# A change to a kernel

A Trainium2 kernel in Tile. Each change is traced through the code before it is run; then its result is given, and at the end why.

## The inputs

From the reference program:

~~~python
D_MODEL = 2048
BATCH = 1
SEQ = 512
DEPTH = 1
DEC_BATCH = 8
DEC_SEQ = 1
PAST_LEN = 4096
PAGE_SIZE = 128
MIX_WIDTH = D_MODEL
DN_WIDTH = MIX_WIDTH // 2
DN_HEADS = 8
DN_HEAD_DIM = DN_WIDTH // DN_HEADS
CONV_W = 4
CHUNK = 64
POOL_WIDTH = MIX_WIDTH - DN_WIDTH
POOL_WINDOWS = (2, 4, 8, 16)
N_POOL_GROUPS = len(POOL_WINDOWS)
POOL_GROUP = POOL_WIDTH // N_POOL_GROUPS
POOL_BUF = max(POOL_WINDOWS) - 1
D_FF = -(-8 * D_MODEL // (3 * 256)) * 256
IN_COLS = 4 * DN_WIDTH + 2 * DN_HEADS + POOL_WIDTH
EPS = 1e-6
kernel_name = "hymba_gdn_pool_decoder_step"
_drawn_inputs = setup_inputs
def setup_inputs(seed: int = 0) -> dict:
    key = jax.random.key(seed)
    ks = jax.random.split(key, 20)
    f32 = jnp.float32
    def nrm(k, shape, scale):
        return jax.random.normal(k, shape, f32) * scale
    x_prompt = nrm(ks[0], (BATCH, SEQ, D_MODEL), 1.0)
    x_sample = nrm(ks[1], (DEC_BATCH, DEC_SEQ, D_MODEL), 1.0)
    state_delta = nrm(ks[2], (DEPTH, DEC_BATCH, DN_HEADS, DN_HEAD_DIM, DN_HEAD_DIM), DN_HEAD_DIM ** -0.5)
    state_conv = nrm(ks[3], (DEPTH, DEC_BATCH, CONV_W - 1, 3 * DN_WIDTH), 1.0)
    state_pool = nrm(ks[4], (DEPTH, DEC_BATCH, POOL_BUF, POOL_WIDTH), 1.0)
    norm_mix = 1.0 + nrm(ks[5], (DEPTH, D_MODEL), 0.02)
    w_in = nrm(ks[6], (DEPTH, D_MODEL, IN_COLS), D_MODEL ** -0.5)
    conv_w = nrm(ks[7], (DEPTH, CONV_W, 3 * DN_WIDTH), CONV_W ** -0.5)
    a_log = jnp.log(jax.random.uniform(ks[8], (DEPTH, DN_HEADS), f32, 1.0, 16.0))
    dt = jnp.exp(jax.random.uniform(ks[9], (DEPTH, DN_HEADS), f32, math.log(1e-3), math.log(1e-1)))
    dt_bias = dt + jnp.log(-jnp.expm1(-dt))
    dn_norm = 1.0 + nrm(ks[10], (DEPTH, DN_HEAD_DIM), 0.02)
    w_pool = nrm(ks[11], (DEPTH, N_POOL_GROUPS, POOL_GROUP, POOL_GROUP), POOL_GROUP ** -0.5)
    pool_scale = 1.0 + nrm(ks[12], (DEPTH, POOL_WIDTH), 0.1)
    w_out = nrm(ks[13], (DEPTH, MIX_WIDTH, D_MODEL), (2 * DEPTH * MIX_WIDTH) ** -0.5)
    norm_ffn = 1.0 + nrm(ks[14], (DEPTH, D_MODEL), 0.02)
    w_gate_up = nrm(ks[15], (DEPTH, D_MODEL, 2 * D_FF), D_MODEL ** -0.5)
    w_down = nrm(ks[16], (DEPTH, D_FF, D_MODEL), (2 * DEPTH * D_FF) ** -0.5)
    norm_final = 1.0 + nrm(ks[17], (D_MODEL,), 0.02)
    return {"x_prompt": x_prompt, "x_sample": x_sample,
            "state_delta": state_delta, "state_conv": state_conv, "state_pool": state_pool,
            "norm_mix": norm_mix, "w_in": w_in, "conv_w": conv_w, "a_log": a_log,
            "dt_bias": dt_bias, "dn_norm": dn_norm, "w_pool": w_pool, "pool_scale": pool_scale,
            "w_out": w_out, "norm_ffn": norm_ffn, "w_gate_up": w_gate_up, "w_down": w_down,
            "norm_final": norm_final}
def setup_inputs(seed=0):
    import zlib
    import numpy as np
    out = dict(_drawn_inputs(seed))
    spreads = {}
    factors = {'dn_norm': 8.0, 'norm_ffn': 5.457, 'norm_final': 2.816}
    for name, (base, spread) in spreads.items():
        noise = np.random.default_rng([zlib.crc32(name.encode()), seed]).standard_normal(out[name].shape)
        drawn = base * np.exp(spread * noise) if base else spread * noise
        out[name] = __import__('jax').numpy.asarray(drawn.astype(out[name].dtype))
    for name, factor in factors.items():
        out[name] = (out[name] * factor).astype(out[name].dtype)
    return out
~~~

## The kernel

This version passes the check below. Parts that the changes do not touch are left out, as marked.

~~~python
from contextlib import ExitStack
import concourse.bass as bass
import concourse.tile as tile
from concourse import mybir
from concourse._compat import with_exitstack
from concourse.masks import make_identity
F32 = mybir.dt.float32
F32R = mybir.dt.float32r
I32 = mybir.dt.int32
AF = mybir.ActivationFunctionType
ALU = mybir.AluOpType
AX = mybir.AxisListType
PSUM = bass.MemoryType.PSUM
DRAM = bass.MemoryType.DRAM
P = 128
D = 2048
KT = D // P
NB = 8
SEQ = 512
NTOK = NB + SEQ
H = 8
NCH = 4
FF = 5632
FT = FF // P
EPS = 1e-6
POOLBUF = 15
CHUNKS = ((0, 264), (264, 520))
HALF = NTOK // 2
FP = FT // 2
SIZES = (7, 7, 8)
HG = 8
BUFS = {
# ... lines 33 to 35 left out
SKEW = 3
AHEAD = 2000
class Weave:
    def __init__(self):
        self.tracks, self.wait, self.now = ([], []), [0, 0], 0
    def add(self, task, track=0, delay=0):
        self.tracks[track].append((task, self.now + delay))
    def step(self):
        self.now += 1
        for i, tasks in enumerate(self.tracks):
            self.wait[i] -= 1
            while tasks and self.wait[i] <= 0 and self.now >= tasks[0][1]:
                n = next(tasks[0][0], None)
                if n is None:
                    tasks.pop(0)
                else:
                    self.wait[i] = n
    def finish(self, track):
        while self.tracks[track]:
            self.step()
@with_exitstack
def decoder_kernel(ctx, tc, x_prompt, x_sample, state_delta, state_conv, state_pool, norm_mix, w_in,
# ... lines 58 to 61 left out
    te, act, dve, pool, sp = nc.tensor, nc.scalar, nc.vector, nc.gpsimd, nc.sync
    const = ctx.enter_context(tc.tile_pool(name="const", bufs=1))
    dram = ctx.enter_context(tc.tile_pool(name="dram", bufs=1, space=DRAM))
    ps_mm = ctx.enter_context(tc.tile_pool(name="ps_mm", bufs=3, space=PSUM))
    ps_dn = ctx.enter_context(tc.tile_pool(name="ps_dn", bufs=5, space=PSUM))
    wpl = ctx.enter_context(tc.tile_pool(name="wpl", bufs=3))
    xs_ = ExitStack()
    xpl = xs_.enter_context(tc.tile_pool(name="xpl", bufs=1))
    mpl = ctx.enter_context(tc.tile_pool(name="mpl", bufs=1, side="right"))
    c1s = ExitStack()
    c1 = c1s.enter_context(tc.tile_pool(name="c1", bufs=1, side="right"))
    def pst():
        return ps_dn.tile([P, 512], F32, tag="dn", name="dn")
    ident = const.tile([P, P], F32, name="ident")
    make_identity(nc, ident)
    ones = const.tile([P, P], F32, name="ones")
    pool.memset(ones, 1.0)
    triu = c1.tile([P, P], F32, name="triu")
    pool.affine_select(out=triu, in_=ones, compare_op=ALU.is_ge, fill=0.0, base=0,
                       pattern=[[1, P]], channel_multiplier=-1)
    stril = c1.tile([P, P], F32, name="stril")
    pool.affine_select(out=stril, in_=ones, compare_op=ALU.is_gt, fill=0.0, base=0,
                       pattern=[[-1, P]], channel_multiplier=1)
    mneg = c1.tile([P, P], F32, name="mneg")
# ... lines 86 to 88 left out
    striu = c1.tile([P, P], F32, name="striu")
    pool.affine_select(out=striu, in_=ones, compare_op=ALU.is_gt, fill=0.0, base=0,
                       pattern=[[1, P]], channel_multiplier=-1)
    i32 = c1.tile([P, 32], F32, name="i32")
    s32 = c1.tile([P, 32], F32, name="s32")
# ... lines 94 to 97 left out
    mhalf = const.tile([P, 8], F32, name="mhalf")
    pool.memset(mhalf, -0.5)
    epst = const.tile([P, 1], F32, name="epst")
    pool.memset(epst, EPS)
    xh = xpl.tile([P, KT, NTOK], F32R, name="xh")
    xl = xpl.tile([P, KT, NTOK], F32R, name="xl")
    mixa = mpl.tile([P, 8, NTOK], F32, name="mixa")
    mixb = mpl.tile([P, 8, NTOK], F32, name="mixb")
    mix = [mixa[:, k, :] for k in range(8)] + [mixb[:, k, :] for k in range(8)]
    xhk = [xh[:, k, :] for k in range(KT)]
    xlk = [xl[:, k, :] for k in range(KT)]
    xs_d = dram.tile([KT, P, NTOK], F32, name="xs_d")
    h_d = dram.tile([KT, P, NTOK], F32, name="h_d")
    a_d = dram.tile([FP, P, 8, HALF], F32, name="a_d")
    weave = Weave()
    def granule(view, k0, n, mcols, parts=None):
        raw = wpl.tile([P, HG * P], F32, tag="raw", name="raw")
        hi = wpl.tile([P, HG * P], F32R, tag="hi", name="hi")
        lo = wpl.tile([P, HG * P], F32R, tag="lo", name="lo")
        f = n * mcols
        def load():
            sp.dma_start(raw[:, :f].rearrange("p (k c) -> p k c", k=n), view[:, k0:k0 + n, :])
        def cut(eng):
            if eng is act:
                act.copy(hi[:, :f], raw[:, :f])
            else:
                dve.tensor_tensor(lo[:, :f], raw[:, :f], hi[:, :f].bitcast(F32), op=ALU.subtract)
# ... lines 125 to 131 left out
        return (hi[:, :f].rearrange("p (k c) -> p k c", k=n),
                lo[:, :f].rearrange("p (k c) -> p k c", k=n))
    def weights(view, K, parts=None):
        ng = -(-K // HG)
        sizes = [K // ng + (1 if i < K % ng else 0) for i in range(ng)]
        out = []
        k0 = 0
        for n in sizes:
            hi, lo = granule(view, k0, n, P, parts)
            for j in range(n):
                out.append((hi[:, j, :], lo[:, j, :]))
            k0 += n
        return out
    def accumulators():
        return [ps_mm.tile([P, c1 - c0], F32, tag="mm", name="mm") for c0, c1 in CHUNKS]
    def step(acc, w, hi, lo, ci, k):
        c0, c1 = CHUNKS[ci]
        wh, wl = w[k]
        te.matmul(acc[ci], wh, hi[k][:, c0:c1], start=(k == 0), stop=False)
        te.matmul(acc[ci], wh, lo[k][:, c0:c1], start=False, stop=False)
        te.matmul(acc[ci], wl, hi[k][:, c0:c1], start=False, stop=(k == len(w) - 1))
    def product(w, hi, lo, evict, acc=None, done=0, skew=SKEW):
        K = len(w)
        acc = acc or accumulators()
        def finish(ci):
            with tc.high_priority(offset=AHEAD):
                evict(ci, *CHUNKS[ci], acc[ci])
# ... lines 159 to 170 left out
    def split(hi, lo, src):
        act.copy(hi, src)
        dve.tensor_tensor(lo, src, hi.bitcast(F32), op=ALU.subtract)
    def part(hk, half, k0=0, k1=8):
        return (mixa, mixb)[hk][:, k0:k1, HALF * half:HALF * half + HALF]
    def subtract(dst, a, b, eng=dve):
        n = dst.shape[1]
        for r in (slice(0, n // 2), slice(n // 2, n)):
            eng.tensor_tensor(dst[:, r, :], a[:, r, :], b[:, r, :], op=ALU.subtract)
    def mixed(k0, k1):
        b11, t1, b21, b22 = (part(hk, half, k0, k1) for hk in range(2) for half in range(2))
        subtract(b22, b22, t1)
        subtract(b21, b21, b22)
        subtract(t1, b22, b11, pool)
    def pow_mhalf(out, src):
        n = src.shape[0]
        pool.tensor_tensor(out, src, mhalf[:n, :src.shape[1]], op=ALU.pow)
    def rsqrt_wide(r, v, t):
        act.activation(t, v, AF.Sqrt)
        dve.reciprocal(r, t)
        dve.tensor_tensor(t, v, r, op=ALU.mult)
        dve.tensor_tensor(t, t, r, op=ALU.mult)
        dve.tensor_scalar(t, t, -0.5, 1.5, op0=ALU.mult, op1=ALU.add)
        dve.tensor_tensor(r, r, t, op=ALU.mult)
    def win_view(c0):
        return w_in[0].rearrange("(k p) c -> p k c", p=P)[:, :, c0:c0 + P]
    prm = const.tile([P, 160], F32, name="prm")
    wba_raw = c1.tile([P, KT, 16], F32, name="wba_raw")
    wba = c1.tile([P, KT, 32], F32R, name="wba")
    adt = c1.tile([P, 2 * H], F32, name="adt")
    def cw(i, t):
        return prm[:, i * 24 + t:i * 24 + t + 1]
    def nmix(k):
        return prm[:, 96 + k:97 + k]
    def nffn(k):
        return prm[:, 112 + k:113 + k]
    def nfin(k):
        return prm[:, 128 + k:129 + k]
    def pscale(k):
        return prm[:, 144 + k:145 + k]
    dnw = prm[:, 152:153]
    with tc.tile_pool(name="ph0", bufs=2) as ph0, tc.high_priority(offset=10 * AHEAD), tc.manual_schedule():
        pr1 = ph0.tile([P, P], F32, name="pr1", bufs=1)
        pr2 = ph0.tile([32, P], F32, name="pr2", bufs=1)
        ss0 = ph0.tile([P, 10], F32, name="ss0", bufs=1)
        rs0 = ph0.tile([P, 8], F32, name="rs0", bufs=1)
        rb = ph0.tile([P, NTOK], F32, name="rb", bufs=1)
        sel = ph0.tile([P, NB], F32, name="sel", bufs=1)
        xts = [ph0.tile([P, D if ti else P], F32, name=f"xt{ti}", bufs=1) for ti in range(5)]
        def span(ti):
            return slice(NB + P * (ti - 1), NB + P * ti) if ti else slice(0, NB)
        def square_sums(ti, eng, cols=slice(0, D), j=0):
            src, out = xts[ti][:, cols], ss0[:, 2 * ti + j:2 * ti + j + 1]
            sq = ph0.tile([P, D], mybir.dt.bfloat16, name=f"sq{j}", bufs=1)[:, :src.shape[1]]
            if eng is act:
                act.activation(sq, src, AF.Square, accum_out=out)
            else:
                dve.scalar_tensor_tensor(sq, src, 1.0, src, op0=ALU.mult, op1=ALU.mult, accum_out=out)
        def roots(ti, parts=1):
            s, r = ss0[:, 2 * ti:2 * ti + 1], rs0[:, ti:ti + 1]
            if parts == 2:
                dve.tensor_tensor(s, s, ss0[:, 2 * ti + 1:2 * ti + 2], op=ALU.add)
            dve.tensor_scalar(s, s, 1.0 / D, EPS, op0=ALU.mult, op1=ALU.add)
            pow_mhalf(r, s)
        def spread(ti):
            dg = ph0.tile([P, P], F32, name="dg")
            dve.tensor_scalar(dg, ident, rs0[:, ti:ti + 1], None, op0=ALU.mult)
            pb = pst()
            te.matmul(pb[:, :P], ones, dg, start=True, stop=True)
            return pb
        def rows(ti, pb):
            dve.tensor_copy(rb[:, span(ti)], pb[:, :P])
        class Block:
            def __init__(self, ti, kg):
                self.ti, self.kg = ti, kg
                self.half = (mixa, mixb)[kg // 2]
                self.raw = self.half[:, 4 * (kg % 2):4 * (kg % 2) + 4, span(ti)]
                self.hi = xh[:, 4 * kg:4 * kg + 4, span(ti)]
                self.lo = xl[:, 4 * kg:4 * kg + 4, span(ti)]
            def turn(self):
                self.pt = pt = pst()
                for kk in range(4):
                    k = 4 * self.kg + kk
                    te.transpose(pt[:, kk * P:(kk + 1) * P], xts[self.ti][:, k * P:(k + 1) * P], ident)
            def fetch(self):
                act.copy(self.raw, self.pt.rearrange("p (k c) -> p k c", k=4))
            def norm(self):
                self.xm = ph0.tile([P, 4, P], F32, name="xm", bufs=4)
                for kk in range(4):
                    dve.scalar_tensor_tensor(self.xm[:, kk, :], self.raw[:, kk, :], nmix(4 * self.kg + kk),
                                             rb[:, span(self.ti)], op0=ALU.mult, op1=ALU.mult)
            def high(self):
                act.copy(self.hi, self.xm)
            def low(self, eng):
                eng.tensor_tensor(self.lo, self.xm, self.hi.bitcast(F32), op=ALU.subtract)
        def load_x(ti):
            sp.dma_start(xts[ti], x_prompt[0][P * (ti - 1):P * ti, :])
# ... lines 268 to 294 left out
        B = [Block(ti, kg) for ti in (1, 2) for kg in range(4)]
        B += [Block(ti, kg) for ti, kg in ((3, 0), (3, 1), (4, 0), (4, 1), (3, 2), (4, 2), (3, 3), (4, 3))]
        def first(ci, k0, k1):
            for k in range(k0, k1):
                step(acc_first, w_first, xhk, xlk, ci, k)
        def second(ci, k0, k1):
            for k in range(k0, k1):
                step(acc_second, w_second, xhk, xlk, ci, k)
        def spill(kg):
            half, r = (mixa, mixb)[kg // 2], slice(4 * (kg % 2), 4 * (kg % 2) + 4)
            sp.dma_start(xs_d[4 * kg:4 * kg + 4].rearrange("k p c -> p k c"), half[:, r, :])
# ... lines 306 to 319 left out
        sb = ph0.tile([P, P], F32, name="sb", bufs=1)
# ... lines 321 to 333 left out
        for half in range(2):
# ... lines 335 to 363 left out
        xms = ph0.tile([P, KT, NB], F32, name="xms", bufs=1)
        for half in range(2):
# ... lines 366 to 427 left out
        for kg in (2, 3, 0, 1):
# ... lines 429 to 435 left out
    HB = H * NB
    u_d = dram.tile([HB, P], F32, name="u_d")
    kns = const.tile([P, H, NB], F32, name="kns")
    sgb = const.tile([P, 2, H, NB], F32, name="sgb")
    with ExitStack() as p1:
        p1.enter_context(tc.manual_schedule(engines={mybir.EngineType.PE}))
        gt = p1.enter_context(tc.tile_pool(name="gt", bufs=1))
        d1 = p1.enter_context(tc.tile_pool(name="d1", bufs=1))
        def d1tile(tag, shape, name, dtype=F32):
            return d1.tile(shape, dtype, tag=tag, name=name, bufs=BUFS[tag])
        def scratch(*tags):
            width = {"nb": 1024, "u": 1024}
            tiles = [[d1tile(t, [P, width.get(t, SEQ)], "sc_" + t), 0] for t in tags]
            def take(n):
                for x in tiles:
                    if x[1] + n <= x[0].shape[1]:
                        x[1] += n
                        return x[0][:, x[1] - n:x[1]]
                raise ValueError(n)
            return take
        gcs = gt.tile([P, NCH, H], F32, name="gcs")
        negc = gt.tile([P, NCH, H], F32, name="negc")
        edec = gt.tile([P, NCH, H], F32, name="edec")
        egl = gt.tile([P, NCH, H], F32, name="egl")
        btok = gt.tile([P, 5, H], F32, name="btok")
        gcr_d = dram.tile([H, SEQ], F32, name="gcr_d")
# ... lines 462 to 542 left out
        scv = gt.tile([P, 24, NB], F32, name="scv")
        spv = gt.tile([P, NB, 8], F32, name="spv")
        ccs = gt.tile([P, NB, 24], F32, name="ccs")
        ccp = gt.tile([P, 3, 24], F32, name="ccp")
        pcs = gt.tile([P, NB, 8], F32, name="pcs")
        pcp = gt.tile([P, POOLBUF, 8], F32, name="pcp")
        kqs = gt.tile([P, H, NB, 2], F32, name="kqs")
        vsm = gt.tile([P, H, NB], F32, name="vsm")
        rcnt = gt.tile([P, 4, 16], F32, name="rcnt")
# ... lines 552 to 567 left out
        def turned(dst, pieces):
            for r0, tiles in pieces:
                pt = pst()
                n = 0
                for t in tiles:
                    m = t.shape[0]
                    te.transpose(pt[:, n:n + m], t, ident[:m, :m])
                    n += m
                dve.tensor_copy(dst[:, r0:r0 + n], pt[:, :n])
                yield 1
# ... lines 578 to 612 left out
        for i in range(2):
            ut = gt.tile([P, 2, NCH, P], F32, name=f"utf{i}")
            pool.memset(ut, 0.0)
            utfs.append(ut)
        sck = gt.tile([P, H, 3, NCH], F32, name="sck")
        nd_d = dram.tile([H, 4, NCH, 32, 32], F32, name="nd_d")
        ud_d = dram.tile([H, 4, 2, NCH, 32, 32], F32, name="ud_d")
        def v3(a):
            return a.rearrange("p (c j) -> p c j", c=NCH)
        def bc3(a):
            return a.rearrange("p (c o) -> p c o", o=1).broadcast_to([P, NCH, P])
        def ck(c):
            return slice(P * c, P * (c + 1))
        def qkv_tile(sec, h, out, w=None, acc=None, done=0):
            t = sec * 8 + h
            ext = d1tile("ext", [P, 3 + SEQ], "ext")
            pool.memset(ext[:, 0:3], 0.0)
            def evict(ci, c0, c1, acc):
                if ci == 0:
                    act.copy(ext[:, 3:3 + 256], acc[:, NB:264])
                    act.copy(ccs[:, :, t], acc[:, 0:NB])
                else:
                    act.copy(ext[:, 3 + 256:3 + 512], acc)
# ... lines 636 to 646 left out
        def decay(h):
            gcb = d1tile("g3", [P, SEQ], "gcb")
            sp.dma_start(gcb, gcr_d[h:h + 1, :].broadcast_to([P, SEQ]))
            dm = d1tile("g3", [P, SEQ], "dm")
            for c in range(NCH):
                dve.scalar_tensor_tensor(dm[:, ck(c)], gcb[:, ck(c)], gcs[:, c, h:h + 1], mneg,
                                         op0=ALU.subtract, op1=ALU.min)
            act.activation(dm, dm, AF.Exp)
            return gcb, dm
        def squares(src, ss):
            junk = d1tile("junk", [P, P], "junk")
            for c in range(NCH):
                act.activation(junk, src[:, ck(c)], AF.Square, accum_out=ss[:, c:c + 1])
# ... lines 660 to 711 left out
        def delta(h, qT, vT):
# ... lines 713 to 760 left out
            S = None
            for c in range(NCH):
                if S is None:
                    R = vs[:, ck(c)]
                else:
# ... lines 766 to 770 left out
                    R = Rt
# ... lines 772 to 774 left out
                W = d1tile("W", [P, P], "W")
# ... lines 776 to 786 left out
                S = S2
# ... lines 788 to 800 left out
        def gate(h, on):
            otp = pst()
            for c in range(NCH):
                te.transpose(otp[:, ck(c)], on[:, ck(c)], ident)
            yield 1
            dve.scalar_tensor_tensor(mix[h][:, NB:NTOK], otp, dnw, mix[h][:, NB:NTOK], op0=ALU.mult, op1=ALU.mult)
# ... lines 807 to 834 left out
        def sample_product(h):
            pk = pst()
            for hf in range(2):
                s0 = d1tile("uu", [P, 4, P], "s0")
                sp.dma_start(s0, state_delta[0, 4 * hf:4 * hf + 4, h].rearrange("b k v -> k b v"))
                for j in range(4):
                    b = 4 * hf + j
                    te.matmul(pk[:, 2 * b:2 * b + 2], s0[:, j, :], kqs[:, h, b, :], start=True, stop=True)
                    yield 1
            dve.tensor_copy(smp["kq"][:, 16 * h:16 * h + 16], pk[:, 0:16])
# ... lines 845 to 892 left out
        def z_tile(h):
            w = weights(win_view(3072 + h * P), KT)
            def evict(ci, c0, c1, acc):
                act.activation(mix[h][:, c0:c1], acc, AF.Silu)
            product(w, xhk, xlk, evict)
        wpv = w_pool[0].rearrange("g (k p) c -> p g k c", p=P)
        def pool_tile(t, operands):
# ... lines 900 to 903 left out
            pool.memset(pe0[:, 0:15], 0.0)
            def evict(ci, c0, c1, acc):
                if ci == 0:
                    act.copy(pe0[:, 15:15 + 256], acc[:, NB:264])
                    act.copy(pcs[:, :, t], acc[:, 0:NB])
                else:
                    act.copy(pe0[:, 15 + 256:15 + 512], acc)
# ... lines 911 to 955 left out
        def qv_tiles(h):
            utf = utfs[h % 2].rearrange("p a c j -> p (a c) j")
            for q in range(4):
                r = slice(32 * q, 32 * q + 32)
                sp.dma_start(utf[r, :, r], ud_d[h, q].rearrange("a c s j -> s (a c) j"))
            qT = d1tile("s0", [P, SEQ], "qT")
            qkv_tile(0, h, qT)
            vT = d1tile("s2", [P, SEQ], "vT")
            qkv_tile(2, h, vT)
            weave.add(delta(h, qT, vT), 0, 1)
# ... lines 966 to 985 left out
        def operands(t):
            gi = t // 2
            if gi not in splits:
                tags = ("ext", "ext") if gi == 3 else (("aq", "vs"), ("qts", "xt_"))[gi % 2]
                dh = [d1tile(x, [P, NTOK], "dh", F32R) for x in tags]
                dl = [d1tile("kd", [P, NTOK], "dl", F32R) for _ in range(2)]
                splits[gi] = dh, dl
            return splits[gi][0][t % 2], splits[gi][1][t % 2]
# ... lines 994 to 1003 left out
        acc_out = [ps_mm.tile([P, HALF], F32, tag="mm", name="mm") for _ in range(3)]
        def step_out(i, half):
            k = order[i]
            (wh, wl), c = w[k], slice(HALF * half, HALF * half + HALF)
            acc = acc_out[2 if half else k // 8]
            start, stop = i == 0 or not half and i == 8, i == KT - 1 or not half and i == 7
            te.matmul(acc, wh, xhk[k][:, c], start=start, stop=False)
            te.matmul(acc, wh, xlk[k][:, c], start=False, stop=False)
            te.matmul(acc, wl, xhk[k][:, c], start=False, stop=stop)
# ... lines 1013 to 1025 left out
    def stacked(name, bufs=1, side="left"):
        stack = ExitStack()
        return stack, stack.enter_context(tc.tile_pool(name=name, bufs=bufs, side=side, reuse_waits="tile"))
    f12s, f12 = stacked("f12", side="right")
    def form_tiles(pool_, name):
        return tuple(pool_.tile([P, 8, HALF], F32R, name=name + x) for x in "hl")
    b11, b21 = form_tiles(f12, "b11"), form_tiles(f12, "b21")
    p2as, p2a = stacked("p2a", side="right")
    sqa = p2a.tile([P, NTOK], F32, name="sqa")
    rb2 = p2a.tile([P, NTOK], F32, name="rb2")
# ... lines 1036 to 1038 left out
    cm = p2.tile([P, 3, HALF], F32, name="cmo")
# ... lines 1040 to 1044 left out
    FORM = {"M1": ("A11", "B11"), "M2": ("A12", "B21"), "M3": ("S4", "B22"), "M4": ("A22", "T4"),
            "M5": ("S1", "T1"), "M6": ("S2", "T2"), "M7": ("S3", "T3")}
    FIRST = ("M1", "M2", "M4", "M7", "M6", "M5", "M3")
    STEADY = ("M1", "M4", "M7", "M6", "M5", "M2", "M3")
# ... lines 1049 to 1051 left out
    def load_raw(src, t=None):
        if t is None:
            t = wpl.tile([P, HG * P], F32, tag="raw", name="raw")
        t = t[:, :src.shape[1] * P]
        sp.dma_start(t.rearrange("p (k c) -> p k c", c=P), src)
        return t
    def cut_raw(raw, pool_=wpl):
        n = raw.shape[1]
        hi = pool_.tile([P, HG * P], F32R, tag="hi", name="hi")[:, :n]
        lo = pool_.tile([P, HG * P], F32R, tag="lo", name="lo")[:, :n]
        act.copy(hi, raw)
        dve.tensor_tensor(lo, raw, hi.bitcast(F32), op=ALU.subtract)
        return [x.rearrange("p (k c) -> p k c", c=P) for x in (hi, lo)]
    def passes(acc, w, form, start=True, stop=True, ks=None):
        (wh, wl), (xf, xg) = w, forms[form]
        for k in ks or range(wh.shape[1]):
            te.matmul(acc, wh[:, k, :], xf[:, k, :], start=start and k == 0, stop=False)
            te.matmul(acc, wh[:, k, :], xg[:, k, :], start=False, stop=False)
            te.matmul(acc, wl[:, k, :], xf[:, k, :], start=False, stop=stop and k == wh.shape[1] - 1)
    class Pair:
        def __init__(self, view, out):
            self.view, self.out, self.raw, self.w, self.bank, self.between = view, out, {}, {}, {}, {}
        def load(self, name, t=None):
            self.raw[name] = load_raw(self.view(int(name[1]) - 1, int(name[2]) - 1), t)
        def cut(self, name, pool_=wpl):
            self.w[name] = cut_raw(self.raw[name], pool_)
        def add(self, name):
            r = self.raw
            a, b, dst, op = {"S3": ("A11", "A21", "A21", ALU.subtract), "S2": ("A22", "S3", "A22", ALU.subtract),
                             "S1": ("S2", "A11", "A11", ALU.add), "S4": ("A12", "S2", "A12", ALU.subtract)}[name]
            r[name] = r[dst]
            dve.tensor_tensor(r[name], r[a], r[b], op=op)
        def multiply(self, n):
            self.bank[n] = pst()[:, :HALF]
            w, form = FORM[n]
            if n in self.between:
                passes(self.bank[n], self.w[w], form, stop=False, ks=range(4))
                self.between[n]()
                passes(self.bank[n], self.w[w], form, start=False, ks=range(4, self.w[w][0].shape[1]))
            else:
                passes(self.bank[n], self.w[w], form)
        def combine(self, n):
            m1, u2, u3 = (cm[:, q, :] for q in range(3))
            b = self.bank
            if n == "M1":
                act.copy(m1, b[n])
            elif n == "M6":
                dve.tensor_tensor(u2, m1, b[n], op=ALU.add)
                dve.tensor_tensor(u3, u2, b["M7"], op=ALU.add)
                self.out(1, 0, u3, b["M4"])
            elif n == "M5":
                self.out(1, 1, u3, b[n])
                dve.tensor_tensor(u2, u2, b[n], op=ALU.add)
            elif n == "M2":
                self.out(0, 0, m1, b[n])
            elif n == "M3":
                self.out(0, 1, u2, b[n])
        def plain(self, hook):
# ... lines 1110 to 1126 left out
            hook(3)
            self.out(0, 1, cm[:, 0, :], c[0])
            self.out(1, 0, cm[:, 1, :], b1)
            passes(c[1], w["A22"], "B22", start=False)
            hook(4)
            self.out(1, 1, cm[:, 1, :], c[1])
    def strassen(pairs, r21, hook, extra, order=FIRST):
        steps = [(q, n) for q in range(len(pairs)) for n in (order if q == len(pairs) - 1 else STEADY)]
        def block(i):
            return (pairs[steps[i][0]], FORM[steps[i][1]][0]) if i < len(steps) else (None, "")
        for i, (q, n) in enumerate(steps):
            j = i % 7
            hook(q, j)
            if q + 1 < len(pairs):
                swap = q + 2 == len(pairs) and order is FIRST
                name = {0: "A21", 2: "A11", 3: "A12" if swap else "A22", 4: "A22" if swap else "A12"}.get(j)
                if name:
                    pairs[q + 1].load(name, r21 if name == "A21" else None)
            (p, name), (p4, name4) = block(i + 3), block(i + 4)
            pool_ = extra if i % 4 == 0 else wpl
            if name4 in ("S1", "S2", "S3"):
                p4.add(name4)
            if name and name != "S4":
                p.cut(name, pool_)
            if name4 == "S4":
                p4.add(name4)
            pairs[q].multiply(n)
            pairs[q].combine(n)
            if name == "S4":
                p.cut(name, pool_)
    def gate_out(i, half, a, b):
        c = slice(HALF * half, HALF * half + HALF)
        dve.tensor_tensor(sg[:, i, c], a, b, op=ALU.add)
        act.activation(sg[:, i, c], sg[:, i, c], AF.Silu)
    def up_out(i, half, a, b):
        dve.tensor_tensor(quarters[:, 4 + 2 * i + half, :], a, b, op=ALU.add)
    def ffn_pair(fp, up):
        return Pair(lambda i, j: wgv[:, 8 * j:8 * j + 8, up * FF + (2 * fp + i) * P:up * FF + (2 * fp + i + 1) * P],
                    up_out if up else gate_out)
    gu = [ffn_pair(fp, up) for fp in range(FP) for up in range(2)]
    def gated(fp):
        dve.tensor_tensor(quarters[:, 0:4, :], quarters[:, 4:8, :],
                          sg.rearrange("p i (h c) -> p (i h) c", h=2), op=ALU.mult)
    def to_dram(fp):
        q = quarters
        pool.tensor_tensor(q[:, 4:8:2, :], q[:, 1:4:2, :], q[:, 0:2, :], op=ALU.subtract)
        pool.tensor_tensor(q[:, 5, :], q[:, 3, :], q[:, 4, :], op=ALU.subtract)
        pool.tensor_tensor(q[:, 7, :], q[:, 2, :], q[:, 5, :], op=ALU.subtract)
        pool.dma_start(a_d[fp], q)
    def sample_state(i):
        h, hf = divmod(i, 2)
        bs = slice(4 * hf, 4 * hf + 4)
        s0 = ssp.tile([P, 4, P], F32, tag="s0", name="s0")
        pool.dma_start(s0, state_delta[0, bs, h].rearrange("b k v -> k b v"))
        ub = ssp.tile([P, 4, P], F32, tag="ub", name="ub")
        r0 = h * NB + 4 * hf
        pool.dma_start(ub.rearrange("p b v -> p (b v)"),
                       u_d[r0:r0 + 4, :].rearrange("(o b) v -> o (b v)", o=1).broadcast_to([P, 4 * P]))
        yield
        kv = kns[:, h, bs].rearrange("p (b o) -> p b o", o=1).broadcast_to([P, 4, P])
        eg = sgb[:, 0, h, bs].rearrange("p (b o) -> p b o", o=1).broadcast_to([P, 4, P])
        pool.tensor_tensor(ub, ub, kv, op=ALU.mult)
        pool.tensor_tensor(s0, s0, eg, op=ALU.mult)
        pool.tensor_tensor(ub, ub, s0, op=ALU.add)
        pool.dma_start(nd_sample[0, bs, h].rearrange("b k v -> k b v"), ub)
        yield
    ctx.enter_context(tc.manual_schedule())
    def roots(half):
        pn = pst()
        for j, t0 in enumerate((0, P, HALF - P)):
            te.matmul(pn[:, 2 * j:2 * j + 2], sqa[:, HALF * half + t0:HALF * half + t0 + P], ones[:, 0:2],
                      start=True, stop=True)
        sv = p2a.tile([P, 3], F32, tag="sv", name="sv")
        rv = p2a.tile([P, 3], F32, tag="rv", name="rv")
        dve.tensor_scalar(sv, pn[:, 0:6].rearrange("p (j o) -> p j o", o=2)[:, :, 0], 1.0 / D, EPS,
                          op0=ALU.mult, op1=ALU.add)
        pow_mhalf(rv, sv)
        return rv
    def diagonals(rv):
        dg = p2a.tile([P, HALF], F32, tag="dg", name="dg", bufs=1)
        for j, (t0, n) in enumerate(((0, P), (P, P), (2 * P, HALF - 2 * P))):
            dve.tensor_scalar(dg[:, t0:t0 + n], ident[:, P - n:P], rv[:, j:j + 1], None, op0=ALU.mult)
        return dg
    def spread(half, dg):
        pb = pst()[:, :HALF]
        te.matmul(pb, ones, dg, start=True, stop=True)
        act.copy(rb2[:, HALF * half:HALF * half + HALF], pb)
    def weighted(half):
        for k in (6, 7):
            x = part(1, half)[:, k, :]
            act.activation(x, x, AF.Copy, scale=nffn(8 + k))
    def normed(hk, half, k0, k1, eng=dve):
        x, rb = part(hk, half, k0, k1), rb2[:, HALF * half:HALF * half + HALF]
        eng.tensor_tensor(x, x, rb.rearrange("p (o c) -> p o c", o=1).broadcast_to([P, k1 - k0, HALF]), op=ALU.mult)
    def mix_t1(k0, k1, eng=dve):
        x = part(0, 0, k0, k1)
        eng.tensor_tensor(x, part(0, 1, k0, k1), x, op=ALU.subtract)
    def cut_form(name, src, k0=0, k1=8):
        hi, lo = forms[name]
        cuts = [slice(k, k + 2) for k in range(k0, k1, 2)]
        for r in cuts:
            act.copy(hi[:, r, :], src[:, r, :])
        for r in cuts:
            dve.tensor_tensor(lo[:, r, :], src[:, r, :], hi[:, r, :].bitcast(F32), op=ALU.subtract)
    clock, ready, weigh = [0], [], []
    def out_pair(m0):
        def out(i, half, a, b):
            x = mix[m0 + i][:, HALF * half:HALF * half + HALF]
            dve.tensor_tensor(x, x, a, op=ALU.add)
            dve.tensor_tensor(x, x, b, op=ALU.add)
            if half:
                ready.append((m0 + i, clock[0]))
        return Pair(lambda i, j: wov[:, 8 * j:8 * j + 8, (m0 + i) * P:(m0 + i + 1) * P], out)
    def squares_out(now=False):
        while ready and (now or ready[0][1] + 1 < clock[0]):
            m, _ = ready.pop(0)
            sq = p2.tile([P, NTOK], F32, tag="sq", name="sq")
            act.activation(sq, mix[m], AF.Square)
            pool.dma_start(h_d[m], mix[m])
            (dve if now else pool).tensor_tensor(sqa, sqa, sq, op=ALU.add)
            weigh.append((m, clock[0] + 3))
        while weigh and (now or weigh[0][1] <= clock[0]):
            m, _ = weigh.pop(0)
            act.activation(mix[m], mix[m], AF.Copy, scale=nffn(m))
    PAIRS = (10, 12, 0, 2, 4, 6)
# ... lines 1252 to 1254 left out
    xr = p2.tile([P, NTOK], F32, name="xr")
# ... lines 1256 to 1261 left out
    for k0 in (0, 6):
# ... lines 1263 to 1267 left out
    def add9(*parts):
        for x, c in parts:
            dve.tensor_tensor(mix[9][:, halves[c]], mix[9][:, halves[c]], acc9[x], op=ALU.add)
# ... lines 1271 to 1281 left out
    for half, c in enumerate(halves):
# ... lines 1283 to 1295 left out
    ready.append((9, 2))
    def between(q, j):
        clock[0] += 1
        squares_out()
# ... lines 1300 to 1322 left out
    def add_to(i, half, acc):
        x = mix[KT - 2 + i][:, HALF * half:HALF * half + HALF]
        dve.tensor_tensor(x, x, acc, op=ALU.add)
    def finish(i, half, acc):
        c = slice(HALF * half, HALF * half + HALF)
        add_to(i, half, acc)
        sq = p2.tile([P, NTOK], F32, tag="sq", name="sq")[:, c]
        act.activation(sq, mix[KT - 2 + i][:, c], AF.Square)
        dve.tensor_tensor(sqa[:, c], sqa[:, c], sq, op=ALU.add)
        act.dma_start(h_d[KT - 2 + i][:, c], mix[KT - 2 + i][:, c])
    for half in range(2):
# ... lines 1334 to 1340 left out
    rv = roots(0)
# ... lines 1342 to 1364 left out
    cm = cmp_.tile([P, 3, HALF], F32, name="cm")
    sg = cmp_.tile([P, 2, NTOK], F32, name="sg")
# ... lines 1367 to 1371 left out
    t4h = fl.tile([P, 8, HALF], F32R, name="T4h")
# ... lines 1373 to 1375 left out
    rv = roots(1)
# ... lines 1377 to 1418 left out
    forms["T4"] = (t4h, fll.tile([P, 8, HALF], F32R, name="T4l"))
# ... lines 1420 to 1436 left out
    QUARTER = ("B11", "B12", "B21", "B22", "T1", "T2", "T3", "T4")
    wdq = w_down[0].rearrange("(q j p) c -> p q j c", j=2, p=P)
    stage, spare, staged = [], [], {}
    def fetch(name, part_):
        n = SIZES[part_]
        staged[name] = []
        for r in range(0, n, 2):
# ... lines 1444 to 1447 left out
            else:
                st = stage[-1][1].tile([P, NTOK], F32, tag="st", name="st", bufs=7)
# ... lines 1450 to 1452 left out
            staged[name].append((r, st))
    def fill(name, part_):
        if name not in staged:
            fetch(name, part_)
        hi, lo = forms[name]
        for r, st in staged.pop(name):
            k = st.shape[1]
            act.copy(hi[:, r:r + k, :], st)
            dve.tensor_tensor(lo[:, r:r + k, :], st, hi[:, r:r + k, :].bitcast(F32), op=ALU.subtract)
    adding = []
    def squares(now=False):
        if ready and (now or ready[0][3] < clock[0]):
            m, c0, c1, _ = ready.pop(0)
            x = mix[m][:, c0:c1]
            first = m == 2 * ORDER[0]
            sq = sq2 if first else wdp.tile([P, NTOK], F32, tag="sq", name="sq")
            act.activation(sq[:, c0:c1], x, AF.Square)
            act.activation(x, x, AF.Copy, scale=nfin(m))
            if not first:
                adding.append((sq[:, c0:c1], sq2[:, c0:c1]))
    def add_up(eng=pool):
        while adding:
            sq, total = adding.pop(0)
            eng.tensor_tensor(total, total, sq, op=ALU.add)
    def down_pair(part_, mp):
        q0, q1 = sum(SIZES[:part_]), sum(SIZES[:part_ + 1])
        def out(i, half, a, b):
            m, c0 = 2 * mp + i, HALF * half
            x = mix[m][:, c0:c0 + HALF]
            dve.tensor_tensor(x, x, a, op=ALU.add)
            dve.tensor_tensor(x, x, b, op=ALU.add)
            if part_ == len(SIZES) - 1:
                if mp == ORDER[-1]:
                    ready.append((m, c0, c0 + HALF, clock[0]))
                elif half:
                    ready.append((m, 0, NTOK, clock[0]))
        return Pair(lambda i, j: wdq[:, q0:q1, j, (2 * mp + i) * P:(2 * mp + i + 1) * P], out)
    ORDER = (3, 2, 5, 6, 7, 4, 0, 1)
    dps = [[down_pair(part_, mp) for mp in ORDER] for part_ in range(len(SIZES))]
    r21s = fb[:, 0:HG * P], sg.rearrange("p i c -> p (i c)")[:, 0:HG * P]
    TAIL = {0: ("+A21",), 2: ("+A11",), 3: ("+A12",), 4: ("+A22",), 5: ("A11",), 6: ("A21",)}
    LAST = {0: ("+A11", "+A21", "+A12", "T3"), 1: ("+A22", "B11"), 2: ("A11",), 3: ("T1", "A21"), 4: ("A12", "B21", "<B22")}
    HEAD = {0: ("B22", "+A11", "+A22", "+A21"), 1: ("+A12",), 2: ("A11", "S3", "T2"), 3: ("A22",), 4: ("-S3", "S2")}
    def turn(events, p, r21, part_=0):
        for x in events:
            if x[0] == "+":
                p.load(x[1:], r21 if x == "+A21" else None)
            elif x[0] in "A-":
                p.cut(x.strip("-"))
            elif x[0] == "S":
                p.add(x)
            elif x[0] == "<":
                fetch(x[1:], part_)
            else:
                fill(x, part_)
    def run(pairs, r21, hook=None, order=FIRST, last=None):
        if stage:
            stage.pop()[0].close()
        def during(q, j):
            if hook:
                hook(q, j)
            if last and q == len(pairs) - 1:
                turn(TAIL.get(j, ()), last, r21)
        xcs, xcp = stacked("xc")
        strassen(pairs, r21, during, xcp, order)
        xcs.close()
        stage.append(stacked("st"))
    def cross(part_, last, done=None, then=None):
        r21, r21_ = r21s if part_ == 0 else r21s[1:] * 2
        last.cut("A12")
        fill("T4", part_)
        last.plain(lambda step: turn(LAST[step], dps[part_][0], r21, part_))
        if done:
            done()
        dps[part_][0].plain(lambda step: turn(HEAD[step], dps[part_][1], r21_, part_))
        if then:
            then()
    def hidden(q, j):
        if j == 1 and q % 2 == 0:
            gated(q // 2)
            to_dram(q // 2)
        if q % 2 == 1 and j in (0, 3) and q < 32:
            next(states[q // 2])
    NT, rv, fins, ots = NTOK // 5, {}, [], {}
    def token_roots(tiles):
        pn = pst()
        n = len(tiles)
        for j, t in enumerate(tiles):
            te.matmul(pn[:NT, 2 * j:2 * j + 2], sq2[:, NT * t:NT * t + NT], ones[:, 0:2], start=True, stop=True)
        sv = wdp.tile([P, 3], F32, tag="sv", name="sv", bufs=2)
        rv = wdp.tile([P, 3], F32, tag="rv", name="rv", bufs=2)
        dve.tensor_scalar(sv[:NT, :n], pn[:NT, 0:2 * n].rearrange("p (j o) -> p j o", o=2)[:, :, 0], 1.0 / D, EPS,
                          op0=ALU.mult, op1=ALU.add)
        pow_mhalf(rv[:NT, :n], sv[:NT, :n])
        return {t: rv[:NT, j:j + 1] for j, t in enumerate(tiles)}
    def tokens(t, r, kgs=range(4)):
        if t not in ots:
            ots[t] = fins[0][1].tile([P, D], F32, name=f"ot{t}")[:NT]
        ot = ots[t]
        for kg in kgs:
            pt = pst()[:NT]
            for kk in range(4):
                te.transpose(pt[:, kk * P:(kk + 1) * P], mix[4 * kg + kk][:, NT * t:NT * t + NT], ident)
            o = ot[:, 512 * kg:512 * (kg + 1)]
            if kg % 2 == 0:
                act.activation(o, pt, AF.Copy, scale=r)
            else:
                dve.tensor_scalar(o, pt, r, None, op0=ALU.mult)
                c = slice(512 * (kg - 1), 512 * (kg + 1))
                if t == 0:
                    sp.dma_start(y_sample.rearrange("b s d -> (b s) d")[:, c], ot[:NB, c])
                r0 = max(NT * t, NB)
                sp.dma_start(y_prompt[0][r0 - NB:NT * t + NT - NB, c], ot[r0 - NT * t:, c])
    def sums(q, j):
        add_up(pool if q < 6 else dve)
        squares(q == 6 and j > 4)
        clock[0] += 1
        if q == 6 and j == 5:
            squares(True)
            add_up(dve)
    sss, ssp = stacked("ss", 2, "right")
    states = [sample_state(i) for i in range(16)]
    run(gu[2:-1], r21s[0], hidden, STEADY, gu[-1])
    sss.close()
    for m in (6, 7):
        pool.dma_start(mix[m], h_d[m])
    cross(0, gu[-1], lambda: gated(FP - 1), lambda: to_dram(FP - 1))
    for mp in ORDER[1:]:
        for m in (2 * mp, 2 * mp + 1):
            pool.dma_start(mix[m], h_d[m])
    for part_ in range(1, len(SIZES)):
        run(dps[part_ - 1][1:-1], r21s[1], None, STEADY, dps[part_ - 1][-1])
        cross(part_, dps[part_ - 1][-1])
    stage.pop()[0].close()
    wds, wdp = stacked("wd", side="right")
    sq2 = wdp.tile([P, NTOK], F32, name="sq2")
    def first_half():
        squares(True)
        rv.update(token_roots((0, 1)))
        add_up(dve)
    dps[-1][-1].between["M3"] = first_half
    run(dps[-1][1:], r21s[1], sums)
    stage.pop()[0].close()
    for x in ("T4", "T3", "T2"):
        fls[x].close()
    fins.append(stacked("fin"))
    tokens(0, rv[0], (0, 1))
    squares(True)
    add_up(dve)
    tokens(0, rv[0], (2, 3))
    rv.update(token_roots((2, 3, 4)))
    for t in range(1, 5):
        tokens(t, rv[t])
    fins[0][0].close()
    for x in ("T1", "B22"):
        fls[x].close()
# ... lines 1609 to 1611 left out
_INS = ['x_prompt', 'x_sample', 'state_delta', 'state_conv', 'state_pool', 'norm_mix', 'w_in', 'conv_w',
        'a_log', 'dt_bias', 'dn_norm', 'w_pool', 'pool_scale', 'w_out', 'norm_ffn', 'w_gate_up', 'w_down',
        'norm_final']
_OUTS = [((1, 512, 2048), 'float32'), ((8, 1, 2048), 'float32'), ((1, 1, 8, 128, 128), 'float32'),
         ((1, 1, 3, 3072), 'float32'), ((1, 1, 15, 1024), 'float32'), ((1, 8, 8, 128, 128), 'float32'),
         ((1, 8, 3, 3072), 'float32'), ((1, 8, 15, 1024), 'float32')]
def kernel(**inputs):
# ... lines 1619 to 1625 left out
    for name in _INS:
        a = _np.ascontiguousarray(inputs[name])
        arrays[f"in_{name}_dram"] = a
        args.append(nc.dram_tensor(f"in_{name}_dram", a.shape, _mybir.dt.from_np(a.dtype), kind="ExternalInput").ap())
    for i, (shape, dtype) in enumerate(_OUTS):
        dt = _mybir.dt.from_np(_np.dtype(dtype))
        args.append(nc.dram_tensor(f"out_{i}_dram", shape, dt, kind="ExternalOutput").ap())
# ... lines 1633 to 1637 left out
~~~

## The check

Each version is built for the chip and then run in the instruction-level simulator with its race detector on. The run must end, and the outputs must be finite and agree with the reference within bounds. A version can fail by a data race, a semaphore race, a deadlock, NaN or inf, wrong values, a read of memory that it has not written, or a refusal by the build. The simulator fills memory that was never written with NaN and refuses most reads of bytes that still belong to an earlier tile. Tile gives a tile its slot at its first write; tiles of one tag take their slots in the order in which the code first writes them, while other ready work may be reordered; a deadlock over slots is found when the kernel is built.

## Change 1, to the kernel above

~~~diff
--- before.py
+++ after.py
@@ -1084,12 +1084,13 @@
         def multiply(self, n):
             self.bank[n] = pst()[:, :HALF]
             w, form = FORM[n]
-            if n in self.between:
-                passes(self.bank[n], self.w[w], form, stop=False, ks=range(4))
-                self.between[n]()
-                passes(self.bank[n], self.w[w], form, start=False, ks=range(4, self.w[w][0].shape[1]))
-            else:
-                passes(self.bank[n], self.w[w], form)
+            k0 = 0
+            for k, task in self.between.get(n, ()):
+                if k > k0:
+                    passes(self.bank[n], self.w[w], form, stop=False, ks=range(k0, k))
+                task()
+                k0 = k
+            passes(self.bank[n], self.w[w], form, ks=range(k0, self.w[w][0].shape[1]))
         def combine(self, n):
             m1, u2, u3 = (cm[:, q, :] for q in range(3))
             b = self.bank
@@ -1130,6 +1131,40 @@
             passes(c[1], w["A22"], "B22", start=False)
             hook(4)
             self.out(1, 1, cm[:, 1, :], c[1])
+    class LastPair(Pair):
+        def __init__(self, view, to, done):
+            super().__init__(view, None)
+            self.to, self.done = to, done
+        def combine(self, n):
+            m1, u2, u3 = (cm[:, q, :] for q in range(3))
+            p = self.bank[n]
+            def add(x, a, b=None):
+                dve.tensor_tensor(x, a, x if b is None else b, op=ALU.add)
+            if n == "M1":
+                act.copy(m1, p)
+                add(self.to(0, 0), m1)
+            elif n == "M2":
+                add(self.to(0, 0), p)
+                self.done(0, 0)
+            elif n == "M4":
+                add(self.to(1, 0), p)
+            elif n == "M7":
+                add(u3, p, m1)
+                add(self.to(1, 0), u3)
+            elif n == "M6":
+                add(self.to(1, 0), p)
+                self.done(1, 0)
+                add(u2, p, m1)
+                add(u3, p)
+                add(self.to(1, 1), u3)
+            elif n == "M5":
+                add(self.to(1, 1), p)
+                self.done(1, 1)
+                add(u2, p)
+                add(self.to(0, 1), u2)
+            elif n == "M3":
+                add(self.to(0, 1), p)
+                self.done(0, 1)
     def strassen(pairs, r21, hook, extra, order=FIRST):
         steps = [(q, n) for q in range(len(pairs)) for n in (order if q == len(pairs) - 1 else STEADY)]
         def block(i):
@@ -1470,23 +1505,31 @@
             act.activation(x, x, AF.Copy, scale=nfin(m))
             if not first:
                 adding.append((sq[:, c0:c1], sq2[:, c0:c1]))
-    def add_up(eng=pool):
+    def add_up(eng=dve):
         while adding:
             sq, total = adding.pop(0)
             eng.tensor_tensor(total, total, sq, op=ALU.add)
     def down_pair(part_, mp):
         q0, q1 = sum(SIZES[:part_]), sum(SIZES[:part_ + 1])
+        def view(i, j):
+            return wdq[:, q0:q1, j, (2 * mp + i) * P:(2 * mp + i + 1) * P]
+        def to(i, half):
+            return mix[2 * mp + i][:, HALF * half:HALF * half + HALF]
         def out(i, half, a, b):
-            m, c0 = 2 * mp + i, HALF * half
-            x = mix[m][:, c0:c0 + HALF]
+            x = to(i, half)
             dve.tensor_tensor(x, x, a, op=ALU.add)
             dve.tensor_tensor(x, x, b, op=ALU.add)
-            if part_ == len(SIZES) - 1:
-                if mp == ORDER[-1]:
-                    ready.append((m, c0, c0 + HALF, clock[0]))
-                elif half:
-                    ready.append((m, 0, NTOK, clock[0]))
-        return Pair(lambda i, j: wdq[:, q0:q1, j, (2 * mp + i) * P:(2 * mp + i + 1) * P], out)
+            if half and part_ == len(SIZES) - 1:
+                ready.append((2 * mp + i, 0, NTOK, clock[0]))
+        def done(i, half):
+            m, c = 2 * mp + i, slice(HALF * half, HALF * half + HALF)
+            sq = wdp.tile([P, NTOK], F32, tag="sq", name="sq")[:, c]
+            act.activation(sq, mix[m][:, c], AF.Square)
+            act.activation(mix[m][:, c], mix[m][:, c], AF.Copy, scale=nfin(m))
+            dve.tensor_tensor(sq2[:, c], sq2[:, c], sq, op=ALU.add)
+        if part_ == len(SIZES) - 1 and mp == ORDER[-1]:
+            return LastPair(view, to, done)
+        return Pair(view, out)
     ORDER = (3, 2, 5, 6, 7, 4, 0, 1)
     dps = [[down_pair(part_, mp) for mp in ORDER] for part_ in range(len(SIZES))]
     r21s = fb[:, 0:HG * P], sg.rearrange("p i c -> p (i c)")[:, 0:HG * P]
@@ -1533,43 +1576,44 @@
             to_dram(q // 2)
         if q % 2 == 1 and j in (0, 3) and q < 32:
             next(states[q // 2])
-    NT, rv, fins, ots = NTOK // 5, {}, [], {}
+    TT = (0, 120, 248, 344, 440, NTOK)
+    rv, fins = {}, []
     def token_roots(tiles):
         pn = pst()
         n = len(tiles)
         for j, t in enumerate(tiles):
-            te.matmul(pn[:NT, 2 * j:2 * j + 2], sq2[:, NT * t:NT * t + NT], ones[:, 0:2], start=True, stop=True)
+            te.matmul(pn[:TT[t + 1] - TT[t], 2 * j:2 * j + 2], sq2[:, TT[t]:TT[t + 1]], ones[:, 0:2], start=True, stop=True)
         sv = wdp.tile([P, 3], F32, tag="sv", name="sv", bufs=2)
-        rv = wdp.tile([P, 3], F32, tag="rv", name="rv", bufs=2)
-        dve.tensor_scalar(sv[:NT, :n], pn[:NT, 0:2 * n].rearrange("p (j o) -> p j o", o=2)[:, :, 0], 1.0 / D, EPS,
-                          op0=ALU.mult, op1=ALU.add)
-        pow_mhalf(rv[:NT, :n], sv[:NT, :n])
-        return {t: rv[:NT, j:j + 1] for j, t in enumerate(tiles)}
-    def tokens(t, r, kgs=range(4)):
-        if t not in ots:
-            ots[t] = fins[0][1].tile([P, D], F32, name=f"ot{t}")[:NT]
-        ot = ots[t]
-        for kg in kgs:
-            pt = pst()[:NT]
-            for kk in range(4):
-                te.transpose(pt[:, kk * P:(kk + 1) * P], mix[4 * kg + kk][:, NT * t:NT * t + NT], ident)
-            o = ot[:, 512 * kg:512 * (kg + 1)]
-            if kg % 2 == 0:
-                act.activation(o, pt, AF.Copy, scale=r)
-            else:
-                dve.tensor_scalar(o, pt, r, None, op0=ALU.mult)
-                c = slice(512 * (kg - 1), 512 * (kg + 1))
-                if t == 0:
-                    sp.dma_start(y_sample.rearrange("b s d -> (b s) d")[:, c], ot[:NB, c])
-                r0 = max(NT * t, NB)
-                sp.dma_start(y_prompt[0][r0 - NB:NT * t + NT - NB, c], ot[r0 - NT * t:, c])
+        rs = wdp.tile([P, 3], F32, tag="rv", name="rv", bufs=2)
+        for j, t in enumerate(tiles):
+            r = slice(0, TT[t + 1] - TT[t])
+            dve.tensor_scalar(sv[r, j:j + 1], pn[r, 2 * j:2 * j + 1], 1.0 / D, EPS, op0=ALU.mult, op1=ALU.add)
+            rv[t] = rs[r, j:j + 1]
+        for j, t in enumerate(tiles):
+            r = slice(0, TT[t + 1] - TT[t])
+            pow_mhalf(rs[r, j:j + 1], sv[r, j:j + 1])
+    def tokens(t, pairs=((2, 3), (1, 0))):
+        n = TT[t + 1] - TT[t]
+        for pair in pairs:
+            ot = (fins[0][1] if fins else wpl).tile([P, HG * P], F32, tag="ot" if fins else "raw", name="ot")[:n]
+            for kg in pair:
+                pt = pst()[:n]
+                for kk in range(4):
+                    te.transpose(pt[:, kk * P:(kk + 1) * P], mix[4 * kg + kk][:, TT[t]:TT[t + 1]], ident)
+                o = ot[:, 512 * (kg % 2):512 * (kg % 2) + 512]
+                if kg % 2 == 0:
+                    act.activation(o, pt, AF.Copy, scale=rv[t])
+                else:
+                    dve.tensor_scalar(o, pt, rv[t], None, op0=ALU.mult)
+            c = slice(512 * min(pair), 512 * (max(pair) + 1))
+            if t == 0:
+                sp.dma_start(y_sample.rearrange("b s d -> (b s) d")[:, c], ot[:NB, :])
+            r0 = max(TT[t], NB)
+            sp.dma_start(y_prompt[0][r0 - NB:TT[t + 1] - NB, c], ot[r0 - TT[t]:, :])
     def sums(q, j):
         add_up(pool if q < 6 else dve)
-        squares(q == 6 and j > 4)
+        squares()
         clock[0] += 1
-        if q == 6 and j == 5:
-            squares(True)
-            add_up(dve)
     sss, ssp = stacked("ss", 2, "right")
     states = [sample_state(i) for i in range(16)]
     run(gu[2:-1], r21s[0], hidden, STEADY, gu[-1])
@@ -1586,23 +1630,19 @@
     stage.pop()[0].close()
     wds, wdp = stacked("wd", side="right")
     sq2 = wdp.tile([P, NTOK], F32, name="sq2")
-    def first_half():
-        squares(True)
-        rv.update(token_roots((0, 1)))
-        add_up(dve)
-    dps[-1][-1].between["M3"] = first_half
+    lastp = dps[-1][-1]
+    lastp.between["M5"] = [(6, lambda: token_roots((0, 1)))]
+    lastp.between["M3"] = [(0, lambda: tokens(0))]
     run(dps[-1][1:], r21s[1], sums)
     stage.pop()[0].close()
     for x in ("T4", "T3", "T2"):
         fls[x].close()
-    fins.append(stacked("fin"))
-    tokens(0, rv[0], (0, 1))
-    squares(True)
-    add_up(dve)
-    tokens(0, rv[0], (2, 3))
-    rv.update(token_roots((2, 3, 4)))
-    for t in range(1, 5):
-        tokens(t, rv[t])
+    fins.append(stacked("fin", 8))
+    tokens(1, ((2, 3),))
+    token_roots((2, 3, 4))
+    tokens(1, ((1, 0),))
+    for t in range(2, 5):
+        tokens(t)
     fins[0][0].close()
     for x in ("T1", "B22"):
         fls[x].close()
~~~

### Trace

1. The hunks in order.
 - `multiply`: `between` becomes a dict of lists of (k, task). It touches the "dn" PSUM banks (5 slots) and the `start`/`stop` flags.
 - `LastPair`: new `combine`, which adds straight into `mix` through `to(i, half)`. It uses `cm` (m1, u2, u3) and calls `done`.
 - `add_up` default engine becomes `dve`.
 - `down_pair`: new `view`, `to`, `done`. `done` takes a tile of tag "sq" in `wdp`, scales `mix[m]` and adds into `sq2`. The last pair of the last part becomes a `LastPair`.
 - `TT` replaces `NT`. `token_roots` fills `rv` in place, with tags "sv"/"rv" of 2 slots. `tokens` takes "raw" from `wpl` or "ot" from `fin`.
 - `sums`: the flush at q == 6, j == 5 goes, and `squares()` is never forced.
 - Tail: `between` on M5 and M3, `fin` with 8 slots, new token order.

2. `multiply`. Does the split group keep its flags? M5 has [(6, task)] and `SIZES[2]` = 8. The first `passes` covers k = 0..5 with `stop=False`, and k = 0 starts. The last covers 6, 7, where `start and k == 0` is false and k = 7 stops. M3 has (0, task): 0 > 0 is false, the task runs, then range(0, 8) is complete. A pair without entries runs range(0, n), as before. The M3 bank is requested before `tokens(0)` asks for its own, but a slot is given at first write, so it holds nothing during the task. Closed.

3. Algebra of `LastPair.combine`. Old results: (0,0) = M1+M2, (1,0) = M1+M6+M7+M4, (1,1) = M1+M6+M7+M5, (0,1) = M1+M6+M5+M3. In order M1, M2, M4, M7, M6, M5, M3: (0,0) takes m1, then M2. (1,0) takes M4, then u3 = M7+M1, then M6. u2 = M6+M1, u3 += M6, and (1,1) takes u3, then M5. u2 += M5, and (0,1) takes u2, then M3. All four match. Each `add` has at most one PSUM input, as the Trainium skill requires of VectorE (a second PSUM tensor reads as zeros). Closed.

4. `done` and the tag "sq". The lines:
 `sq = wdp.tile([P, NTOK], F32, tag="sq", name="sq")[:, c]`
 `act.activation(sq, mix[m][:, c], AF.Square)`
 `dve.tensor_tensor(sq2[:, c], sq2[:, c], sq, op=ALU.add)`
 The pool comes from `stacked("wd", side="right")`, whose default is `bufs=1`, and neither "sq" call passes `bufs`. One slot therefore serves both `squares` and `done`. `squares` writes its tile at once but leaves the read for later: `adding.append((sq[:, c0:c1], sq2[:, c0:c1]))`, issued by the next `add_up`. Can `done` write a new "sq" tile between those two?

5. The clock by hand. `sums` does `add_up`, `squares()`, `clock[0] += 1`, and `strassen` calls `hook(q, j)` before `multiply` and `combine`. An item recorded in step s carries the value after that step's increment, X. The hook of s+1 tests X < X, false, and moves to X+1. The hook of s+2 tests X < X+1, true, and pops one item. An item thus pops two hooks later.
 - First trips: m = 6 and 7 are left by `cross`. The hook (0,0) pops none, (0,1) pops 6 into `sq2`, and (0,2) pops 7 into a "sq" tile, which (0,3) adds.
 - Middle, STEADY order: M5 at j = 4 gives m = 2mp+1, popped at j = 6. M3 at j = 6 gives m = 2mp, popped at (q+1, 1). No backlog forms.
 - Last: q = 5 is mp = 0. M5 at (5,4) gives m = 1, popped at (5,6) and added at (6,0). M3 at (5,6) gives m = 0, rejected at (6,0) and popped at (6,1).

6. Step (6,1) in order. The hook runs `add_up`, which finds `adding` empty, since nothing was popped at (6,0). Then `squares()` pops m = 0: a "sq" tile, call it A, is written over 0..520 by ScalarE, and (A, sq2) goes into `adding`. Then comes the product. For q = 6 the order is FIRST, so j = 1 is M2, not M4. `combine("M2")` adds into (0,0) and calls `done(0, 0)`, which wants a second "sq" tile, B. A's read is only issued by `add_up` in the hook (6,2), after B's write in the code.

7. Could ready work be reordered so that A is read first? The chain is:
 - B's first write needs the only slot, hence A's release, hence every accessor of A, including the add `total, total, sq` at (6,2).
 - That add reads and writes `sq2[:, 0:520]`.
 - `done(0, 0)` reads and writes `sq2[:, 0:260]` earlier in the code, so the (6,2) add must follow it.
 - The add in `done(0, 0)` reads B, so it follows B's write.
 The chain closes on itself: B's write, A's release, the (6,2) add, the `done` add, B's write. Reordering cannot break it. `tc.manual_schedule()`, entered before this phase, gives no more freedom. Both adds are also on VectorE (`pool if q < 6 else dve`), a strict FIFO by the Trainium skill.

8. Check of the premises. Does the old code meet the same thing? There the only writer of "sq" was `squares`, and at (6,1) with `now` false it popped m = 0, then (6,2) added it with no writer between. The forced flush at (6,5) was followed by `add_up`. The conflict is new, through `done` in M2. Is `LastPair` built for this pair? `part_ == len(SIZES) - 1 and mp == ORDER[-1]` holds for `dps[2][7]`, mp = 1, which is q = 6 of `dps[-1][1:]`. The finding stands on printed lines.

9. Remaining places. `token_roots((0, 1))` within M5 reads `sq2[:, 0:248]`, inside half 0, whose last term is `done(1, 0)` at M6; in order. `pow_mhalf` works on [n, 1] SBUF operands on GpSimd, with `rs` written before its use as a scale.

10. `tokens(0)`: n = 120, and it reads `mix` columns 0..120, all in half 0 and scaled by then (m = 2, 3 by `done`, m = 0 at (6,1)). The prompt DMA moves `ot[8:, :]`, 112 rows, into rows 0..112. Tile 4 covers 440..520 into rows 432..512. Pair (1, 0) writes both halves of columns 0..1024. Right.

11. Space: `fin` holds 8 × 4 KiB = 32 KiB where five tiles of 8 KiB stood, so it shrinks.

12. Weighing. Algebra, flags, indices and token tiles hold. One fault is met, on every schedule: the single "sq" slot is wanted by `done(0, 0)` while the tile of m = 0 still awaits an addition that must come after it. This is a slot cycle, so the forecast is a deadlock found at the build, before any value is computed.

Verdict before the run: it deadlocks (chance of passing: 4 in 100).

### Result

The version deadlocked.

~~~text
DeadlockException: Deadlock detected!
Tile sq_25262 (needed by I-25263, InstActivation from kernel.py::1527) is waiting for a slot of tag 'sq' (without tag= or offset=, a tile's tag is its name) of pool 'wd' (bufs=1); all of that tag's slots are held by sq_25228.
If the tiles on a line above must be live at the same time, raise bufs= for their tag or give some of them another tag.
  line 1673, in kernel: with _tile.TileContext(nc) as tc:
~~~

## Trying a fix

Steps 6 and 7 found this: `sq_25262` is B, wanted by the Square in `done` (I-25263), and `sq_25228` is A in the single slot of `wd`. A's pending addition must come before B's first write; draining `adding` in `done` supplies that without more SBUF.

~~~diff
--- before.py
+++ after.py
@@ -1524,4 +1524,5 @@
         def done(i, half):
             m, c = 2 * mp + i, slice(HALF * half, HALF * half + HALF)
+            add_up()
             sq = wdp.tile([P, NTOK], F32, tag="sq", name="sq")[:, c]
             act.activation(sq, mix[m][:, c], AF.Square)
~~~

At M2 `add_up()` now adds A before B is taken, so A's release no longer depends on B. Later `done` calls find `adding` empty and consume their own tile at once. No space is added; only the order of one sum changes. The main risk is a second fault hidden by the early build stop, such as the "raw" tiles of `tokens(0)` or the "dn" banks; both counts appear to close, with the left-out lines unseen. Chance of passing: 88 in 100.

The patched version passed the check.

The pass confirms that the deadlock is gone and that no second fault showed in this check; the patched version was not run on a chip. The patch cures the fault: the read of A no longer has to follow work that needs B. It gives up only the deferral of one addition into `sq2`. Two slots for "sq" would be another place to mend, at 2080 more bytes per partition, and no run tested that.

## Why change 1 failed

Deciding rule: when all slots of a tag are held, one must be released, by the last use of its tile, before another tile of that tag is first written; if that last use must follow work that needs the new tile, neither can proceed. The message shows this, and the code supplies `bufs=1` and the order. In the kernel before the change, `squares` alone wrote this tag of `wd`, and `add_up` ran between its tiles.

On a chip. The build stops while the instructions are being ordered, so no program exists and nothing reaches a chip.

The trace in hindsight. The forecast was right. Steps 4 to 7 decided it and hold. The message confirms the tag, the pool, its slot count and the instruction in `done`; it prints no m, so that the holder is the tile of m = 0 comes from the recount of the code.

Recounted and holding: the two-hook delay, q = 5 being mp = 0 and q = 6 being mp = 1, `SIZES[2]` = 8 split as 0..5 and 6, 7, the four sums of step 3, 112 prompt rows, and 32 KiB in `fin` against 40 KiB before. No deciding step rested on left-out lines. The pass of the patched version settles the remaining doubts of steps 2, 3, 9, 10 and 11 for the simulator, since it shares that code.

To carry over. When a change adds a first write to a tag, or delays the last use of an earlier tile of that tag, count the slots held at each first write. If none is free, check whether a last use that would release one must follow work that needs the new tile. Where reads wait in a deferred list, run the hook and step order by hand to find where they are issued.
